# A change to a kernel

A Trainium2 kernel in Tile. Each change is traced through the code before it is run; then its result is given, and at the end why.

## The inputs

From the reference program:

~~~python
D_MODEL = 2048
BATCH = 1
SEQ = 256
DEPTH = 2
N_MIXERS = 2
N_HGRN_LAYERS = (DEPTH + N_MIXERS - 1) // N_MIXERS
N_NSA_LAYERS = DEPTH // N_MIXERS
RMS_EPS = 1e-6
HGRN_HEAD_DIM = 128
HGRN_HEADS = D_MODEL // HGRN_HEAD_DIM
HGRN_WIDTH = HGRN_HEADS * HGRN_HEAD_DIM
HGRN_CHUNK = 64
NSA_HEAD_DIM = 128
NSA_HEADS = D_MODEL // NSA_HEAD_DIM
NSA_KV_GROUPS = 4
NSA_HPG = NSA_HEADS // NSA_KV_GROUPS
NSA_WIDTH = NSA_HEADS * NSA_HEAD_DIM
NSA_KV_WIDTH = NSA_KV_GROUPS * NSA_HEAD_DIM
N_BRANCH = 3
CMP_BLOCK = 32
CMP_STRIDE = 16
SEL_BLOCK = 64
N_SELECT = 16
WINDOW = 512
PHI_HIDDEN = 128
Q_BLOCK = 32
NSA_PROJ_SIZES = (NSA_WIDTH,) + (NSA_KV_WIDTH,) * 6 + (NSA_HEADS * N_BRANCH, NSA_WIDTH)
NSA_PROJ = sum(NSA_PROJ_SIZES)
NUM_BUCKETS = 32
MAX_DISTANCE = 128
NEG_INF = -1e30
FORCE_SCORE = 1e9
kernel_name = "hybrid_hgrn2_nsa_interleaved"
_first_inputs = setup_inputs
_narrow_inputs = setup_inputs
~~~

The reference program's inputs, by name, type and shape:

~~~text
x: float32 [1, 256, 2048]
norm_gains: float32 [2, 2048]
final_gain: float32 [2048]
rel_bias: float32 [32, 16]
hgrn_lb: float32 [3, 2048]
hgrn_w_in: float32 [1, 2048, 8192]
hgrn_head_gain: float32 [1, 128]
hgrn_w_out: float32 [1, 2048, 2048]
nsa_w_in: float32 [1, 2048, 7216]
nsa_pe_k: float32 [1, 32, 128]
nsa_pe_v: float32 [1, 32, 128]
nsa_phi_k_w1: float32 [1, 4096, 128]
nsa_phi_k_b1: float32 [1, 128]
nsa_phi_k_w2: float32 [1, 128, 128]
nsa_phi_v_w1: float32 [1, 4096, 128]
nsa_phi_v_b1: float32 [1, 128]
nsa_phi_v_w2: float32 [1, 128, 128]
nsa_w_out: float32 [1, 2048, 2048]
~~~

## The kernel

This version passes the check below. Parts that the changes do not touch are left out, as marked.

~~~python
from contextlib import ExitStack
import concourse.bass as bass
import concourse.tile as tile
from concourse import mybir
from concourse._compat import with_exitstack
from concourse.masks import make_identity
F32 = mybir.dt.float32
F32R = mybir.dt.float32r
I32 = mybir.dt.int32
U32 = mybir.dt.uint32
AF = mybir.ActivationFunctionType
ALU = mybir.AluOpType
AX = mybir.AxisListType
P = 128
D = 2048
S = 256
KT = D // P
NH = 16
HD = 128
G = 4
EPS = 1e-6
NEG = -1e30
PIECE = 1024
RAW_BUFS = 6
SPLIT_BUFS = 4
LOAD_AHEAD = 8
SPLIT_AHEAD = 4
BIAS_BUFS = 2
HEAD = 4
CMP_BLOCK = 32
CMP_STRIDE = 16
NCMP = (S - CMP_BLOCK) // CMP_STRIDE + 1
QSCALE = HD ** -0.5
BUCKETS = 32
T5_LO = [0, 1, 2, 3, 4, 5, 6, 7, 8, 9, 10, 11, 12, 13, 14, 15]
T5_LO += [min(n for n in range(16, 129) if n ** 16 >= 16 ** 16 * 8 ** k) for k in range(16)]
C_Q, C_KC, C_VC, C_KS, C_VS, C_KW, C_VW, C_GATE, C_Z = 0, 2048, 2560, 3072, 3584, 4096, 4608, 5120, 5168
@with_exitstack
def kernel_body(ctx: ExitStack, tc: tile.TileContext, x, norm_gains, final_gain, rel_bias,
# ... lines 40 to 44 left out
    w_in1, w_out1, w_in2, w_out2 = hgrn_w_in[0], hgrn_w_out[0], nsa_w_in[0], nsa_w_out[0]
    const = ctx.enter_context(tc.tile_pool(name="const", bufs=1))
    dram = ctx.enter_context(tc.tile_pool(name="dram", bufs=1, space=bass.MemoryType.DRAM))
    raws = ctx.enter_context(tc.tile_pool(name="raws", bufs=RAW_BUFS))
    splits = ctx.enter_context(tc.tile_pool(name="splits", bufs=SPLIT_BUFS))
    psm = ctx.enter_context(tc.tile_pool(name="psm", bufs=4, space=bass.MemoryType.PSUM))
    psa = ctx.enter_context(tc.tile_pool(name="psa", bufs=4, space=bass.MemoryType.PSUM))
    ypool = ctx.enter_context(tc.tile_pool(name="ypool", bufs=1))
    ctx.enter_context(tc.manual_schedule())
    def main_bank():
        return psm.tile([P, 512], F32, tag="main", name="mainps")
    def aux_bank():
        return psa.tile([P, 512], F32, tag="aux", name="auxps")
    gn = const.tile([32, P], F32, name="gn")
    nc.scalar.dma_start(gn, norm_gains.rearrange("a (h d) -> (a h) d", d=P))
    ident = const.tile([P, P], F32, name="ident")
    make_identity(nc, ident)
    nc.scalar.activation(ident[:, 0:1], ident[:, 0:1], AF.Identity)
    mhalf = const.tile([P, 8], F32, name="mhalf")
    nc.gpsimd.memset(mhalf, -0.5)
    def rstd_of(dst, ssq, n):
        nc.gpsimd.tensor_scalar(dst, ssq, 1.0 / n, EPS, op0=ALU.mult, op1=ALU.add)
        nc.gpsimd.tensor_tensor(dst, dst, mhalf[:, :dst.shape[-1]], op=ALU.pow)
    def bcast_rows(dst, scaled, rstd):
        yield
        tp = aux_bank()
        for tt in range(2):
            nc.tensor.transpose(tp[:, tt * P:(tt + 1) * P], rstd[:, tt:tt + 1].to_broadcast([P, P]), ident)
        yield
        nc.vector.tensor_copy(dst, tp[:, :S])
        nc.vector.tensor_scalar(scaled, tp[:, :S], QSCALE, None, op0=ALU.mult)
# ... lines 76 to 79 left out
    def per_piece(ncols):
        return max(1, PIECE // ncols)
    def add_own(load, fn, done=None, see=None):
        plan.append((dict(load=load, fn=fn, done=done, before=None, see=see), None, bool(done)))
    def add_chunk(w, c0, ncols, kind, src, done=None, before=None, late=False, extra=None, cuts=None, take=None):
        n = max(1, PIECE // ncols)
        if cuts is None:
            cuts = [list(range(k, min(k + n, KT))) for k in range(0, KT, n)]
        ch = dict(w=w, c0=c0, n=ncols, kind=kind, src=src, done=done, before=before, late=late, take=take)
        for i, kts in enumerate(cuts):
            plan.append((ch, kts, i == len(cuts) - 1))
            for more in (extra or {}).get(i, ()):
                more()
    def add_halves(w, c0, src, done, extra=None):
        for a in range(2):
            own = {i - 4 * a: m for i, m in (extra or {}).items() if i // 4 == a}
            add_chunk(w, c0 + 256 * a, 256, "t", src, lambda ps, a=a: done(a, ps), extra=own)
    def emit_load(i):
        ch, kts, _ = plan[i]
        raw = raws.tile([P, PIECE], F32, tag="raw", name="raw")
        if ch is None or "load" in ch:
            (kts if ch is None else ch["load"])(raw)
            return raw
        n = ch["n"]
        nc.sync.dma_start(raw[:, :len(kts) * n].rearrange("p (k c) -> p k c", c=n),
                          ch["w"][kts[0] * P:(kts[-1] + 1) * P, ch["c0"]:ch["c0"] + n]
                          .rearrange("(k p) c -> p k c", p=P))
        return raw
    def emit_hi(i):
        ch, kts, _ = plan[i]
        raw = loaded.pop(i)
        if ch is None:
            return None
        m = PIECE if kts is None else len(kts) * ch["n"]
        hi = splits.tile([P, PIECE], F32R, tag="hi", name="hi")
        nc.scalar.copy(hi[:, :m], raw[:, :m])
        return raw, hi
    def emit_lo(i):
# ... lines 118 to 121 left out
        raw, hi = parts[i]
        lo = splits.tile([P, PIECE], F32R, tag="lo", name="lo")
# ... lines 124 to 129 left out
    def mm3(dst, ah, al, bh, bl, first, last):
        for n, (a, b) in enumerate(((ah, bh), (ah, bl), (al, bh))):
            nc.tensor.matmul(dst, a, b, start=first and n == 0, stop=last and n == 2, skip_group_check=True)
    def emit_products(i, between=None):
# ... lines 134 to 149 left out
        def feature_major(f, k, hv, lv):
            fs, ps = slice(f * P, (f + 1) * P), ch["ps"][f]
            nc.tensor.matmul(ps, hv[:, fs], xx[:, k].rearrange("p a t -> p (a t)"), start=k == 0, stop=False,
                             skip_group_check=True)
            nc.tensor.matmul(ps[:, S:], lv[:, fs], xh[:, k], start=False, stop=k == KT - 1, skip_group_check=True)
        def token_major(k, hv, lv, tts):
            for tt in tts:
                ts = slice(tt * P, (tt + 1) * P)
                mm3(ch["ps"][tt], ah[:, k, ts], al[:, k, ts], hv, lv, k == 0 and (tt == 0 or not ch["one"]),
                    k == KT - 1)
        hv, lv = parts.pop(i)
        if ch["late"] and kts[0] * n >= PIECE:
            ch["held"] += [(k, hv[:, j], lv[:, j]) for j, k in enumerate(kts)]
            if last:
                for tt in range(2):
                    for k, h, l in ch["held"]:
                        token_major(k, h, l, (tt,))
                    ch["late"](tt, ch["ps"][tt])
            return
        if ch["kind"] == "t":
            for f in range(n // P):
                for j, k in enumerate(kts):
                    feature_major(f, k, hv[:, j], lv[:, j])
                if f == 1 and between:
                    between()
            return
        for j, k in enumerate(kts):
            token_major(k, hv[:, j], lv[:, j], (0, 1))
    def run(gen, delay=0):
        def late():
            for _ in range(2 * delay):
                yield
            yield from gen
        steps.append(late())
    def advance():
        for g in list(steps):
            try:
                next(g)
            except StopIteration:
                steps.remove(g)
    def drain():
        while steps:
            advance()
    def beyond(i, ahead):
        while ahead > 0 and i < len(plan):
            ahead -= plan[i][0] is not None
            i += 1
        return i
    def prefetch(i, ahead):
        n = len(plan)
        while state["hi"] < beyond(i, ahead):
            parts[state["hi"]] = emit_hi(state["hi"])
            state["hi"] += 1
        while state["lo"] < beyond(i, ahead - 1):
            emit_lo(state["lo"])
            state["lo"] += 1
        while state["load"] < min(n, i + LOAD_AHEAD, state["lo"] + RAW_BUFS):
            loaded[state["load"]] = emit_load(state["load"])
            state["load"] += 1
    def start_piece(i):
        while state["hi"] <= min(i, len(plan) - 1):
            j = state["hi"]
            ch, kts, _ = plan[j]
            starting = ch and ch["before"]
            if starting and j:
                ch["before"](kts)
            prefetch(j, 1)
            while state["lo"] <= j:
                emit_lo(state["lo"])
                state["lo"] += 1
            if starting and not j:
                ch["before"](kts)
            prefetch(j, 0)
    def flush():
        start_piece(1)
        finished = None
        for i, (ch, kts, last) in enumerate(plan):
            starting = ch is not None and ch["before"]
            if ch is not None:
                if finished:
# ... lines 230 to 234 left out
            if ch is None:
                continue
            emit_products(i, (lambda: start_piece(i + 2)) if starting else None)
            if last and ch.get("take"):
                ch["take"](ch["ps"])
            if last and ch["done"]:
                finished = lambda ch=ch: ch["done"](ch.get("ps"))
            advance()
    x1_dram = dram.tile([S, D], F32, name="x1_dram")
    bias_dram = dram.tile([NH, 384], F32, name="bias_dram")
    ctxs = {n: ExitStack() for n in ("xg", "fk", "start")}
    xgp = ctxs["xg"].enter_context(tc.tile_pool(name="xgp", bufs=1))
    xx = xgp.tile([P, KT, 2, S], F32R, name="xx")
    xh, xl = xx[:, :, 0], xx[:, :, 1]
    fkp = ctxs["fk"].enter_context(tc.tile_pool(name="fkp", bufs=1))
    yh = ypool.tile([P, KT, S], F32R, name="yh")
    yl = ypool.tile([P, KT, S], F32R, name="yl")
    rstd0 = const.tile([P, 2], F32, name="rstd0")
    rstd1 = const.tile([P, 2], F32, name="rstd1")
    rbc = const.tile([P, S], F32, name="rbc")
    rbcq = const.tile([P, S], F32, name="rbcq")
    pcol = const.tile([P, 2, P], F32, name="pcol")
    gcol = const.tile([P, 32], F32, name="gcol")
    lb = const.tile([P, NH], F32, name="lb")
    oml = const.tile([P, NH], F32, name="oml")
    masks = const.tile([P, 6, 32], U32, name="masks")
    rowmask = const.tile([P, 1], F32, name="rowmask")
    rb2 = rbc[:, None, :].to_broadcast([P, 2, S])
    rbq2 = rbcq[:, None, :].to_broadcast([P, 2, S])
    pair = lambda ap: ap.rearrange("p (a t) -> p a t", a=2)
    hgain = pcol[:, 0, 48:49]
    def gather(ps, outs):
        outs = [o[:, a * S:(a + 1) * S] for o in outs for a in range(2)]
        for p, o in zip(ps, outs):
            nc.scalar.copy(o, p[:, S:])
        for p, o in zip(ps, outs):
            nc.vector.tensor_add(o, p[:, :S], o)
    flat = lambda ap: ap.rearrange("p a t -> p (a t)")
    sp = ctxs["start"].enter_context(tc.tile_pool(name="start", bufs=1))
    xt = sp.tile([P, 2, D], F32, name="xt")
    zeros = sp.tile([P, P], F32, name="zeros")
    nc.vector.memset(zeros, 0.0)
    ssqp = sp.tile([P, 2, 4], F32, name="ssqp")
    ssq = sp.tile([P, 2], F32, name="ssq")
    junk = sp.tile([P, 512], F32, name="junk")
    def load_x(c):
        cs = slice(c * 256, (c + 1) * 256)
        nc.sync.dma_start(xt[:, :, cs], x_rows[:, cs].rearrange("(t p) c -> p t c", p=P))
    def split_x(kts):
        if kts[0] % 2:
            return
        c = kts[0] // 2
        tps = [aux_bank() for _ in range(2)] if c == 0 else [aux_bank()] * 2
        tps = [tps[0][:, :S], tps[1][:, S:]]
        for i in range(2):
# ... lines 290 to 295 left out
        for i in range(2):
            k = 2 * c + i
            nc.vector.scalar_tensor_tensor(xl[:, k, :], tps[i], gcol[:, k:k + 1], xh[:, k, :].bitcast(F32),
                                           op0=ALU.mult, op1=ALU.subtract)
    def norm_x():
        for _ in range(3):
            yield
        for c in range(4):
            for tt in range(2):
                nc.scalar.activation(junk, xt[:, tt, c * 512:(c + 1) * 512], AF.Square,
                                     accum_out=ssqp[:, tt, c:c + 1])
                yield
                yield
        nc.vector.reduce_sum(ssq, ssqp, axis=AX.X)
        rstd_of(rstd0, ssq, D)
    prow = sp.tile([P, 2, P], F32, name="prow")
    brow = const.tile([NH, 384], F32, name="brow")
    rb = sp.tile([BUCKETS, NH], F32, name="rb")
    def load_parameters():
        nc.gpsimd.dma_start(prow[0:48, 0, :], hgrn_lb.rearrange("a (h d) -> (a h) d", d=HD))
        nc.gpsimd.dma_start(prow[48:49, 0, :], hgrn_head_gain)
        nc.gpsimd.dma_start(prow[49:50, 0, :], phi_k_b1)
        nc.gpsimd.dma_start(prow[50:51, 0, :], phi_v_b1)
        nc.gpsimd.dma_start(prow[0:32, 1, :], nsa_pe_k[0])
        nc.gpsimd.dma_start(prow[32:64, 1, :], nsa_pe_v[0])
        nc.gpsimd.dma_start(rb, rel_bias)
    def setup():
        si = sp.tile([P, 32], I32, name="si")
        ti = sp.tile([P, 32], I32, name="ti")
        nc.gpsimd.iota(si, pattern=[[0, 32]], base=0, channel_multiplier=1)
        nc.gpsimd.iota(ti, pattern=[[1, 32]], base=0, channel_multiplier=0)
        pidx = sp.tile([P, 1], F32, name="pidx")
        nc.gpsimd.iota(pidx, pattern=[[0, 1]], base=0, channel_multiplier=1, allow_small_or_imprecise_dtypes=True)
        thr = sp.tile([P, 7, 32], F32, name="thr")
        for l in range(7):
            nc.gpsimd.memset(thr[:, l], float(2 ** l // 2))
        bk = sp.tile([BUCKETS, 256], F32, name="bk")
        for b in range(BUCKETS):
            n0, n1 = T5_LO[b], (T5_LO[b + 1] if b + 1 < BUCKETS else 256)
            nc.gpsimd.memset(bk[:, n0:n1], float(b))
        nc.gpsimd.memset(brow, NEG)
# ... lines 337 to 339 left out
        xi = sp.tile([P, 32], I32, name="xi")
        nc.vector.tensor_tensor(xi, si, ti, op=ALU.bitwise_xor)
        nc.vector.tensor_scalar(rowmask, pidx, float(CMP_BLOCK - 1), None, op0=ALU.is_ge)
        oneh = sp.tile([BUCKETS, 256], F32, name="oneh")
        nc.vector.tensor_scalar(oneh, bk, pidx[:BUCKETS], None, op0=ALU.is_equal)
        gt = sp.tile([P, 32], F32, name="gt")
        nc.vector.tensor_tensor(gt, ti, si, op=ALU.is_ge)
        xf = sp.tile([P, 32], F32, name="xf")
# ... lines 348 to 351 left out
        cg = sp.tile([P, 7, 32], F32, name="cg")
        nc.vector.tensor_tensor(cg, xf[:, None, :].to_broadcast([P, 7, 32]), thr, op=ALU.is_ge)
        nc.vector.tensor_mul(cg, cg, gt[:, None, :].to_broadcast([P, 7, 32]))
        mf = sp.tile([P, 6, 32], F32, name="mf")
        nc.vector.tensor_sub(mf, cg[:, 0:6], cg[:, 1:7])
# ... lines 357 to 363 left out
        yield
        nc.vector.tensor_copy(pcol.rearrange("p a b -> p (a b)"), pp[:, :2 * P])
        nc.vector.tensor_copy(brow[:, HD - 1:HD - 1 + 256], pp[:NH, 256:512])
        yield
        lb3 = pcol[:, 0, 0:48].rearrange("p (a h) -> p a h", a=3)
        lbm = sp.tile([P, NH], F32, name="lbm")
        lbe = sp.tile([P, 3, NH], F32, name="lbe")
        nc.vector.tensor_max(lbm, lb3[:, 0], lb3[:, 1])
        nc.vector.tensor_max(lbm, lbm, lb3[:, 2])
        nc.vector.tensor_sub(lbe, lb3, lbm[:, None, :].to_broadcast([P, 3, NH]))
        yield
        nc.scalar.activation(lbe, lbe, AF.Exp)
        lbs = sp.tile([P, NH], F32, name="lbs")
# ... lines 377 to 380 left out
        nc.vector.tensor_mul(lb, lbe[:, 0], lbs)
        nc.vector.tensor_scalar(oml, lb, -1.0, 1.0, op0=ALU.mult, op1=ALU.add)
    def store_bias():
        nc.gpsimd.dma_start(bias_dram, brow)
        yield
    HG = {}
    def f_take(a, ps):
        HG["F", a] = fkp.tile([P, 512], F32, tag=f"Fg{a}", name="Fg")
        HG["K", a] = fkp.tile([P, 512], F32, tag=f"Kg{a}", name="Kg")
        gather(ps, [HG["K", a]])
    def f_of(s, a):
# ... lines 392 to 399 left out
        for h in range(2):
            hs = slice(h * S, (h + 1) * S)
            c = 4 * s + 2 * a + h
            nc.vector.tensor_scalar(Fg[:, hs], Fg[:, hs], oml[:, c:c + 1], lb[:, c:c + 1], op0=ALU.mult, op1=ALU.add)
            nc.vector.tensor_scalar(Kg[:, hs], Kg[:, hs], oml[:, c:c + 1], None, op0=ALU.mult)
    def q_of(a, ps):
        HG["Q", a] = HG["pool"].tile([P, 2, 512], F32, tag=f"QQ{a}", name="QQ")
        q = HG["Q", a][:, 0]
        gather(ps, [q])
        nc.vector.tensor_mul(pair(q), pair(q), rbq2)
    def v_done(ps):
        vt = HG["pool"].tile([P, 2, 512], F32, tag="vt", name="vt")
        for tt in range(2):
            nc.scalar.activation(vt[:, tt], ps[tt], AF.Copy, scale=rstd0[:, tt:tt + 1])
        HG["v"] = vt
    def z_done(ps):
        sz = HG["pool"].tile([P, 2, 512], F32, tag="sz", name="sz")
        for tt in range(2):
            nc.scalar.activation(sz[:, tt], ps[tt], AF.Silu, scale=rstd0[:, tt:tt + 1])
        HG["z"] = sz
    def scores_of(a):
# ... lines 421 to 423 left out
        TT = pool.tile([P, 512], F32, tag=f"TT{a}", name="TT")
        QL = pool.tile([P, 2, 512], F32, tag=f"QL{a}", name="QL")
        KL = pool.tile([P, 2, 512], F32, tag=f"KL{a}", name="KL")
# ... lines 427 to 429 left out
        def to_next(h, src, dst):
            n = 512 // (2 * h)
            Tv = chain["T"].rearrange("p (n two) -> p n two", two=2)
            for x, y, half in ((src[0], dst[0], 1), (src[1], dst[1], 0)):
                xv, yv = (z.rearrange("p (n two h) -> p n two h", two=2, h=h) for z in (x, y))
                nc.vector.tensor_mul(yv[:, :, half], xv[:, :, half],
                                     Tv[:, :, 1 - half:2 - half].to_broadcast([P, n, h]))
                if src is not dst:
                    nc.scalar.copy(yv[:, :, 1 - half], xv[:, :, 1 - half])
# ... lines 439 to 443 left out
        def small_tiles(dst, q, k, cols=32):
            for j in range(4):
                for b in range(4):
                    cs = slice(j * P + 32 * b, j * P + 32 * b + 32)
                    qs = q[:, cs] if cols == 32 else QQ[:, 0:2, cs]
                    nc.tensor.matmul(dst[32 * b:32 * b + 32, j] if cols == 32 else dst[32 * b:32 * b + 32, :, j],
                                     k[:, cs], qs, start=True, stop=True, tile_position=(0, 32 * b))
        def lev_bank():
            return aux_bank().rearrange("p (l j t) -> p l j t", l=4, j=4)
        def pick(levels, bank):
            for n, i in enumerate(levels):
                nc.vector.copy_predicated(S32, masks[:, i, None, :].to_broadcast([P, 4, 32]), bank[:, n])
        nc.vector.tensor_mul(Q1, QQ[:, 0], Fg)
        yield
# ... lines 458 to 498 left out
        to_next(32, sets[2], sets[2])
        HG["far", a] = Q5, K5, lambda: to_next(64, sets[2], sets[2])
        if a == 1:
            yield
            yield
            yield from far_of()
    def far_of():
# ... lines 506 to 522 left out
        for a in range(2):
            ST = HG["ST", a]
# ... lines 525 to 527 left out
    def mix_of(s, a):
# ... lines 529 to 539 left out
        oss = hg.tile([P, 4], F32, tag="oss", name="oss")
        rs = hg.tile([P, 4], F32, tag="rs", name="rs")
        y = hg.tile([P, 2, 2, P], F32, tag=f"y{a}", name="y")
# ... lines 543 to 549 left out
        for tt in range(2):
            for hh in range(2):
                nc.vector.scalar_tensor_tensor(y[:, tt, hh], ov[:, tt, hh], rs[:, 2 * tt + hh:2 * tt + hh + 1],
                                               sz[:, tt, (2 * a + hh) * P:(2 * a + hh + 1) * P],
                                               op0=ALU.mult, op1=ALU.mult)
        yield
        yield
# ... lines 557 to 565 left out
        yield
        nc.vector.scalar_tensor_tensor(dl, yt, hgain, dh.bitcast(F32), op0=ALU.mult, op1=ALU.subtract)
    def open_hg():
        drain()
        ctxs.pop("start").close()
        ctxs["hg"] = ExitStack()
        HG["pool"] = ctxs["hg"].enter_context(tc.tile_pool(name="hg", bufs=1))
        for a in range(2):
            HG["ST", a] = HG["pool"].tile([P, 2, 3, P], F32, name=f"ST{a}")
            nc.gpsimd.memset(HG["ST", a], 0.0)
            HG["S32", a] = HG["pool"].tile([P, 4, 32], F32, name=f"S32{a}")
            nc.gpsimd.memset(HG["S32", a], 0.0)
    X = (xh, xl)
    for s in range(4):
        def on_f(a, ps, s=s):
            f_take(a, ps)
            run(f_of(s, a))
        def on_first(ps):
            open_hg()
            run(bcast_rows(rbc, rbcq, rstd0), 1)
            for a in range(2):
                run(f_of(0, a), 2 + a)
            run(store_bias(), 8)
        def on_q(a, ps):
            q_of(a, ps)
            run(scores_of(a), a)
        def on_z(ps, s=s):
            z_done(ps)
            run(mix_of(s, 0))
            run(mix_of(s, 1), 1)
        if s == 0:
            add_chunk(w_in1, 2048, 512, "t", X, on_first, before=split_x,
                      cuts=[[0], [1]] + [[k, k + 1] for k in range(2, KT, 2)],
                      take=lambda ps: [f_take(a, ps[2 * a:2 * a + 2]) for a in range(2)])
        else:
            add_halves(w_in1, 2048 + 512 * s, X, on_f)
        add_halves(w_in1, 512 * s, X, on_q)
        add_chunk(w_in1, 4096 + 512 * s, 512, "n", X, v_done)
        add_chunk(w_in1, 6144 + 512 * s, 512, "n", X, on_z)
    ssq1 = const.tile([P, 2, 4], F32, name="ssq1")
    ssum = const.tile([P, 2], F32, name="ssum")
    tok = lambda ap, c0, n: ap[:, c0:c0 + n].rearrange("(t p) c -> p t c", p=P)
    res = {}
    def residual(name, ap, c0, n):
        return lambda: plan.append((None, residual_load(name, ap, c0, n), False))
    def residual_load(name, ap, c0, n):
        def load(raw):
            res[name] = raw[:, :2 * n].rearrange("p (t c) -> p t c", t=2)
            nc.sync.dma_start(res[name], tok(ap, c0, n))
        return load
    def x1_of(c, ps):
        x1p, xr = ctxs["x1p"], res["x", c]
        x1 = x1p.tile([P, 2, 512], F32, tag="x1", name="x1")
        sq = x1p.tile([P, 512], F32, tag="sq", name="sq")
# ... lines 620 to 636 left out
        yield
        for k, src in zip(ks, srcs):
            nc.vector.scalar_tensor_tensor(xl[:, k, :], src, gcol[:, 16 + k:17 + k], xh[:, k, :].bitcast(F32),
                                           op0=ALU.mult, op1=ALU.subtract)
        yield
        for tt in range(2):
            nc.scalar.activation(sq, x1[:, tt], AF.Square, accum_out=ssq1[:, tt, c:c + 1])
        if c == 3:
            yield
            yield
            nc.vector.reduce_sum(ssum, ssq1, axis=AX.X)
            rstd_of(rstd1, ssum, D)
            yield
            yield
            yield from bcast_rows(rbc, rbcq, rstd1)
    def on_x1(c):
        def done(ps):
            if c == 0:
                drain()
                ctxs.pop("hg").close()
                ctxs.pop("fk").close()
                ctxs["x1c"] = ExitStack()
                ctxs["x1p"] = ctxs["x1c"].enter_context(tc.tile_pool(name="x1p", bufs=2))
            run(x1_of(c, ps))
        return done
    for c in range(4):
        add_chunk(w_out1, 512 * c, 512, "n", (yh, yl), on_x1(c),
                  extra={1: [residual(("x", c - 1), x_rows, 512 * (c - 1), 512)]} if c else None)
    NS = {}
    def open_ns():
        drain()
        ctxs.pop("x1p")
        ctxs.pop("x1c").close()
        ctxs["ns"] = ExitStack()
        NS["p2"] = ctxs["ns"].enter_context(tc.tile_pool(name="ns", bufs=2))
        n1 = ctxs["ns"].enter_context(tc.tile_pool(name="ns1", bufs=1))
        for name, shape in (("K", [P, G, 536]), ("Vs", [P, 2, 512]), ("Vw", [P, 2, 512])):
            NS[name] = [n1.tile(shape, F32R, name=name + part) for part in "hl"]
        NS["gate"] = n1.tile([P, 2, NH, 3], F32, name="gate")
        NS["one"] = n1.tile([P, 1], F32, name="one")
        nc.gpsimd.memset(NS["one"], 1.0)
        scratch = NS["p2"].tile([P, 816], F32, tag="L", name="scratch", bufs=1)
        NS["w2k"], NS["w2v"] = scratch[:, 0:P], scratch[:, P:2 * P]
        NS["abs"] = scratch[:, 256:512]
        NS["pew"] = scratch[:, 644:772]
        NS["hid"], NS["gelu"] = (scratch[:, c0:c0 + 64].rearrange("p (g n) -> p g n", g=G) for c0 in (512, 576))
        NS["bia"] = scratch[:, 640:641]
        nc.gpsimd.memset(NS["hid"][:, :, NCMP:], 0.0)
        for name, shape in (("Vc", [P, 512]), ("pc", [P, 2, 2, P])):
            NS[name] = n1.tile(shape, F32R, name=name)
            nc.gpsimd.memset(NS[name].bitcast(F32), 0.0)
        nc.gpsimd.dma_start(NS["w2k"], phi_k_w2[0])
        nc.gpsimd.dma_start(NS["w2v"], phi_v_w2[0])
    def zs_take(ps):
        if "p2" not in NS:
            open_ns()
        z = NS["p2"].tile([P, 2, S], F32, tag="zs", name="zs")
        gather(ps, [flat(z)])
        return z
    def kc_done(name):
        def done(a, ps):
            z = zs_take(ps)
            nc.vector.tensor_mul(z, z, rb2)
            NS["kz", a] = z
            if a == 1:
                run(compress(name, [NS["kz", 0], z]))
        return done
    def compress(name, kz):
        kk = NS["kk"] = NS["p2"].tile([P, 16, P], F32R, tag="kk", name="kk", bufs=1)
        by_position = lambda part, j: kk[:, :, 64 * part + 32 * j:64 * part + 32 * j + 32].rearrange("p q m -> p m q")
        srcs = [(j, flat(kz[j]).rearrange("p (m q) -> p m q", q=16)) for j in range(2)]
        yield
        for j, src in srcs:
            nc.scalar.copy(by_position(0, j), src)
        yield
        yield
        for j, src in srcs:
            nc.vector.tensor_sub(by_position(1, j), src, by_position(0, j).bitcast(F32))
    def compress_products(name, i):
        def products(wh, wl):
            if i == 0:
                NS[name, "ps"] = aux_bank()
            kk = NS["kk"]
            parts_ = [t.rearrange("p (a q c) -> p a q c", a=2, q=4) for t in (wh, wl)]
            for q in range(4):
                for n, w in enumerate(parts_):
                    nc.tensor.matmul(NS[name, "ps"][:, :256], kk[:, 4 * i + q, :], w[:, :, q, :],
                                     start=i == 0 and q == 0 and n == 0, stop=i == 3 and q == 3 and n == 1,
                                     skip_group_check=True)
        return products
    def embedding(pe0, i):
        def see(raw):
            w, acc = raw.rearrange("p (a q c) -> p a q c", a=2, q=4), NS["pew"]
            pe = pcol[:, 1, pe0 + 4 * i:pe0 + 4 * i + 4]
            pe = bass.AP(tensor=pe.tensor, offset=pe.offset, ap=[list(pe.ap[0]), [16, 2], [1, 4], [0, P]])
            nc.gpsimd.tensor_tensor(w, w, pe, op=ALU.mult)
            for n in (512, 256, 128):
                nc.gpsimd.tensor_tensor(raw[:, :n], raw[:, :n], raw[:, n:2 * n], op=ALU.add)
            if i == 0:
                nc.gpsimd.tensor_copy(acc, raw[:, :P])
            else:
                nc.gpsimd.tensor_tensor(acc, acc, raw[:, :P], op=ALU.add)
        return see
    def phi(name, b1, finish):
        ab = NS[name, "ps"]
        abs_, hid_all, bia = NS["abs"], NS["hid"], NS["bia"]
        hid, t1 = hid_all[:, :, :NCMP], NS["gelu"][:, :, :NCMP]
        nc.scalar.copy(abs_, ab[:, :256])
        yield
        abt = aux_bank()
        for a in range(2):
            nc.tensor.transpose(abt[:, a * P:(a + 1) * P], abs_[:, a * P:(a + 1) * P], ident)
        nc.tensor.matmul(abt[:, 256:257], NS["pew"], NS["one"], start=True, stop=True)
        yield
        nc.vector.tensor_add(bia, b1, abt[:, 256:257])
        av, al, bv, bl = (abt[:, 64 * n:64 * n + 64].rearrange("p (g m) -> p g m", g=G) for n in range(4))
        nc.vector.tensor_scalar(hid, av[:, :, :NCMP], bia, None, op0=ALU.add)
        nc.vector.tensor_add(hid, hid, al[:, :, :NCMP])
        nc.vector.tensor_add(hid, hid, bv[:, :, 1:])
        nc.vector.tensor_add(hid, hid, bl[:, :, 1:])
        nc.vector.tensor_mul(t1, hid, hid)
        nc.vector.tensor_scalar(t1, t1, 0.044715, 1.0, op0=ALU.mult, op1=ALU.add)
        nc.vector.tensor_mul(t1, t1, hid)
        yield
        yield
        nc.scalar.activation(t1, t1, AF.Sigmoid, scale=1.5957691216057308)
        yield
        yield
        nc.vector.tensor_mul(hid, hid, t1)
        yield
        cp = aux_bank()
        finish(cp, hid_all)
    def split_of(src, hi, lo, col=None, apart=2):
        for s_, h in zip(src, hi):
            if col is None:
                nc.scalar.copy(h, s_)
            else:
                nc.scalar.activation(h, s_, AF.Copy, scale=col[0])
                col = col[1:] + col[:1]
        for _ in range(apart):
            yield
        for s_, h, l in zip(src, hi, lo):
            if col is None:
                nc.vector.tensor_sub(l, s_, h.bitcast(F32))
            else:
                nc.vector.scalar_tensor_tensor(l, s_, col[0], h.bitcast(F32), op0=ALU.mult, op1=ALU.subtract)
                col = col[1:] + col[:1]
    def finish_k(cp, hid):
        n = NCMP + 1
        nc.tensor.matmul(cp[:, :G * n], NS["w2k"], hid.rearrange("p g n -> p (g n)"), start=True, stop=True)
        cp = cp[:, :G * n].rearrange("p (g n) -> p g n", g=G)
        run(split_of([cp, cp[:, :, 0:8]], *([t[:, :, 264:280], t[:, :, 0:8]] for t in NS["K"])))
    def finish_v(cp, hid):
        for g in range(G):
            nc.tensor.matmul(cp[:NCMP, g * P:(g + 1) * P], hid[:, g, :NCMP], NS["w2v"], start=True, stop=True)
        v, cp = NS["Vc"], cp[:NCMP]
        nc.scalar.copy(v[0:NCMP], cp)
        nc.scalar.copy(v[32:32 + NCMP], cp)
        nc.vector.tensor_sub(v[64:64 + NCMP], cp, v[0:NCMP].bitcast(F32))
    def k_done(off):
        def done(a, ps):
            z = zs_take(ps)
            nc.vector.tensor_mul(z, z, rb2)
            run(split_of([z], *([t[:, 2 * a:2 * a + 2, off:off + 256]] for t in NS["K"])))
        return done
    def vs_done(ps):
        run(split_of(ps, *([t[:, tt] for tt in range(2)] for t in NS["Vs"]),
                     [rstd1[:, tt:tt + 1] for tt in range(2)], apart=0))
        NS["values"] = True
    def vw_done(j):
        n = 280 if j == 0 else 232
        def done(ps):
            gate = NS["gate"]
            run(split_of([p[:, :n] for p in ps], *([t[:, tt, 280 * j:280 * j + n] for tt in range(2)] for t in NS["Vw"]),
                         [rstd1[:, tt:tt + 1] for tt in range(2)], apart=0))
            if j == 1:
                for tt in range(2):
                    nc.scalar.activation(gate[:, tt].rearrange("p h c -> p (h c)"), ps[tt][:, 232:280], AF.Sigmoid,
                                         scale=rstd1[:, tt:tt + 1])
                NS["bias"] = {}
                for a in range(2):
                    get_bias(0, a)
                nc.vector.tensor_scalar(gate[:, 0, :, 0], gate[:, 0, :, 0], rowmask, None, op0=ALU.mult)
        return done
    def q_done1(g):
        def done(a, ps):
            q = zs_take(ps)
            nc.vector.tensor_mul(q, q, rbq2)
            run(q_split(g, a, q))
            if g == 0 and a == 1:
                for n in range(G):
                    run(attend(n), HEAD * G * n + 13)
        return done
    def q_split(g, a, q):
        yield
        NS["q", g, a] = [NS["p2"].tile([P, 2, S], F32R, tag="q" + part, name="q" + part, bufs=3) for part in "hl"]
        yield from split_of([q], *([t] for t in NS["q", g, a]))
    def get_bias(g, a):
        b = NS["p2"].tile([P, 2, S], F32, tag="bias", name="bias", bufs=BIAS_BUFS)
        src = bias_dram[4 * g + 2 * a:4 * g + 2 * a + 2, :]
        nc.gpsimd.dma_start(b, bass.AP(tensor=src.tensor, offset=src.offset, ap=[[1, P], [384, 2], [1, S]]))
        NS["bias"][a] = b
    def attend(g):
# ... lines 840 to 843 left out
        def logits(h):
            b0, b1, b2 = aux_bank(), aux_bank(), aux_bank()
            ks = [t[:, g] for t in NS["K"]]
            first = [bass.AP(tensor=k.tensor, offset=k.offset, ap=[list(k.ap[0]), [280, 2], [1, 136]]) for k in ks]
            for tt, dst, (kh, kl) in ((0, b0[:, 0:272], first), (1, b1[:, 0:272], [k[:, 8:280] for k in ks]),
                                      (1, b2[:, 0:256], [k[:, 280:536] for k in ks])):
                qh, ql = (t[:, h % 2, tt * P:(tt + 1) * P] for t in NS["q", g, h // 2])
                mm3(dst, qh, ql, kh, kl, True, True)
            l = ns.tile([P, 816], F32, tag="L", name="L", bufs=1)
            mx = ns.tile([P, 6], F32, tag="mx", name="mx")
            sm = ns.tile([P, 6], F32, tag="sm", name="sm")
            bi = bias[h // 2][:, h % 2]
            bi = bass.AP(tensor=bi.tensor, offset=bi.offset + S - 1, ap=[list(bi.ap[0]), [-1, S]])
            nc.gpsimd.memset(l[:, 263:288], 0.0)
            prt = ((1, b0[:, 8:136], bi[:, 128:256], l[:, 0:128]),
                   (0, b0[:, 0:7], bi[:, 159:256:16], l[:, 256:263]),
                   (2, b0[:, 136:264], bi[:, 128:256], l[:, 128:256]),
                   (4, b1[:, 0:256], bi, l[:, 304:560]),
                   (3, b1[:, 256:271], bi[:, 31:256:16], l[:, 288:303]),
                   (5, b2[:, 0:256], bi, l[:, 560:816]))
            L[h] = l, sm, prt, mx
        def biased(h):
            l, sm, prt, mx = L[h]
            for i, lg, b, dst in prt:
                nc.vector.tensor_tensor_reduce(out=dst, in0=lg, in1=b, op0=ALU.add, op1=ALU.max, scale=1.0,
                                               scalar=-3e38, accum_out=mx[:, i:i + 1])
            nc.vector.tensor_scalar(mx, mx, -1.0, None, op0=ALU.mult)
        def exps(h):
            l, sm, prt, mx = L[h]
            for i, lg, b, dst in prt:
                nc.scalar.activation(dst, dst, AF.Exp, bias=mx[:, i:i + 1], accum_out=sm[:, i:i + 1])
        def weigh(h):
            l, sm, prt, _ = L[h]
            sm3 = sm.rearrange("p (t c) -> p t c", t=2)
            nc.vector.reciprocal(sm, sm)
            nc.vector.tensor_mul(sm3, sm3, gate[:, :, 4 * g + h, :])
            for i, lg, b, dst in prt:
                if i in (4, 5):
                    nc.scalar.activation(dst, dst, AF.Copy, scale=sm[:, i:i + 1])
                else:
                    nc.vector.tensor_scalar(dst, dst, sm[:, i:i + 1], None, op0=ALU.mult)
        def transposes(h):
            l, _, _, _ = L.pop(h)
            a, hh = h // 2, h % 2
            if hh == 0:
                pT[a] = [ns.tile([P, 6, 2, P], F32R, tag="p" + part, name="p" + part, bufs=1) for part in "hl"]
            t1, t2 = aux_bank(), aux_bank()
            for i, c0 in enumerate((0, 128, 304, 432)):
                nc.tensor.transpose(t1[:, i * P:(i + 1) * P], l[:, c0:c0 + P], ident)
            for i, c0 in enumerate((560, 688)):
                nc.tensor.transpose(t2[:, i * P:(i + 1) * P], l[:, c0:c0 + P], ident)
            nc.tensor.transpose(t2[:47, 256:384], l[:, 256:303], ident)
            L["t", h] = t1, t2
        def evacuate(h):
# ... lines 898 to 902 left out
            pc = NS["pc"][:, hh]
            for n, (t, ks) in enumerate(srcs):
                nc.scalar.copy(ph[:, ks, hh, :], t)
                for tt in range(2 - 2 * n):
                    nc.scalar.copy(pc[64:64 + NCMP, tt], t2[32 * tt:32 * tt + NCMP, 256:384])
            for n, (t, ks) in enumerate(srcs):
                nc.vector.tensor_sub(pl[:, ks, hh, :], t, ph[:, ks, hh, :].bitcast(F32))
                if n == 0:
# ... lines 911 to 914 left out
        def values(a, half):
            if half == 0:
                pT["o"] = aux_bank()
                if a == 0:
                    if g == 0:
                        NS["ot"] = ns.tile([P, 2, 1024], F32, tag="kk", name="ot", bufs=1)
# ... lines 921 to 925 left out
            Vs, Vw, Vc = NS["Vs"], NS["Vw"], NS["Vc"]
            blocks = ((Vs, 0, 0), (Vw, 0, 1)) if half == 0 else ((Vs, 0, 2), (Vs, 1, 3), (Vw, 0, 4), (Vw, 1, 5))
            dst = o[:, half * S:(half + 1) * S]
            for n, (v, st, i) in enumerate(blocks):
                mm3(dst, *(t[:, st, gs] for t in v), *(t[:, i].rearrange("p h t -> p (h t)") for t in pT[a]),
                    half == 0 and n == 0, False)
            nc.tensor.matmul(dst, Vc[:79, gs], NS["pc"][:79, :, half], start=False, stop=True, skip_group_check=True)
        def values_out(a):
            o = pT["o"]
            nc.scalar.copy(pT["ot"][:, 2 * a:2 * a + 2], o.rearrange("p (t h c) -> p h t c", t=2, h=2))
            NS["out", g, a] = True
        turns = {}
        def at(slot, after, f, *a):
            turns.setdefault(2 * slot + after, []).append((f, a))
        for h in range(4):
            at(HEAD * h, 1, logits, h)
            at(HEAD * h + 1, 0, biased, h)
            at(HEAD * h + 1, 1, exps, h)
            at(HEAD * h + 2, 0, weigh, h)
            at(HEAD * h + 3, 1, transposes, h)
            at(HEAD * h + 3, 1, evacuate, h)
        for a in range(2):
            n = HEAD * (2 * a + 2)
            at(n, 1, values, a, 0)
            at(n + 1, 1, values, a, 1)
            at(n + 2, 0, values_out, a)
        if g + 1 < G:
            for a in range(2):
                at(3 * HEAD + 1, 1, get_bias, g + 1, a)
        for n in range(max(turns) + 1):
            for f, a in turns.get(n, ()):
                f(*a)
            yield
    def z_done1(g):
        def done(a, ps):
            z = zs_take(ps)
            nc.vector.tensor_mul(z, z, rb2)
            NS["z", a] = z
            if a == 1:
                run(gated(g, [NS["z", 0], z]))
        return done
    def gated(g, zs):
        ks = [slice(4 * g + 2 * a, 4 * g + 2 * a + 2) for a in range(2)]
        yield
        for a in range(2):
            nc.scalar.activation(zs[a], zs[a], AF.Silu)
        if g + 1 < G:
            nc.scalar.activation(NS["one"], NS["one"], AF.Exp, scale=0.0)
        yield
        yield
        for a in range(2):
            while ("out", g, a) not in NS:
                yield
            nc.vector.tensor_mul(zs[a], zs[a], NS["o", g][:, a])
            yield
            yield
            nc.scalar.copy(yh[:, ks[a]], zs[a])
            yield
            nc.vector.tensor_sub(yl[:, ks[a]], zs[a], yh[:, ks[a]].bitcast(F32))
    def w1_piece(name, w1, i, b1, pe0, finish):
        wv = w1[0].rearrange("(a q d) c -> d a q c", a=2, d=P)
        def load(raw):
            rv = raw.rearrange("p (a q c) -> p a q c", a=2, q=4)
            for a in range(2):
                nc.sync.dma_start(rv[:, a], wv[:, a, 4 * i:4 * i + 4])
        def done(_):
            run(phi(name, b1, finish))
        return lambda: add_own(load, compress_products(name, i), done if i == 3 else None, embedding(pe0, i))
    kw1 = lambda i: w1_piece("kc", phi_k_w1, i, pcol[:, 0, 49:50], 0, finish_k)
    vw1 = lambda i: w1_piece("vc", phi_v_w1, i, pcol[:, 0, 50:51], 32, finish_v)
    add_halves(w_in2, C_KC, X, kc_done("kc"),
              extra={1: [residual(("x", 3), x_rows, 1536, 512)]})
    add_halves(w_in2, C_VC, X, kc_done("vc"),
              extra={3 + i: [kw1(i)] for i in range(4)})
    add_halves(w_in2, C_KS, X, k_done(8), extra={3 + i: [vw1(i)] for i in range(4)})
    add_halves(w_in2, C_KW, X, k_done(280))
    add_halves(w_in2, C_Q, X, q_done1(0))
    for j in range(2):
        add_chunk(w_in2, C_VW + 280 * j, 280, "n", X, vw_done(j))
    add_chunk(w_in2, C_VS, 512, "n", X, vs_done)
    for kind, g in (("q", 1), ("z", 0), ("q", 2), ("z", 1), ("q", 3), ("z", 2), ("z", 3)):
        if kind == "q":
            add_halves(w_in2, C_Q + 512 * g, X, q_done1(g))
        else:
            add_halves(w_in2, C_Z + 512 * g, X, z_done1(g))
    FN = {}
    def open_fin():
        drain()
        ctxs.pop("ns").close()
        ctxs.pop("xg").close()
        ctxs["fin"] = ExitStack()
        fin = ctxs["fin"].enter_context(tc.tile_pool(name="fin", bufs=1))
        for name, shape in (("x2", [P, 2, D]), ("fg", [P, D]), ("ssq", [P, 2, 4]), ("ss", [P, 2]), ("ms", [P, 2, 3]),
                            ("sq", [P, 512])):
            FN[name] = fin.tile(shape, F32, name="fin_" + name)
        nc.gpsimd.dma_start(FN["fg"], bass.AP(tensor=final_gain.tensor, offset=final_gain.offset,
                                              ap=[[0, P], [1, D]]))
    def x2_of(c, c0, n, ps):
        x2 = FN["x2"][:, :, c0:c0 + n]
        for tt in range(2):
            nc.vector.tensor_add(x2[:, tt], ps[tt], res["x1", c][:, tt])
        yield
        for tt in range(2):
            nc.scalar.activation(FN["sq"][:, :n], x2[:, tt], AF.Square, accum_out=FN["ssq"][:, tt, c:c + 1])
        yield
        for tt in range(2):
            nc.vector.tensor_mul(x2[:, tt], x2[:, tt], FN["fg"][:, c0:c0 + n])
        if c == 3:
            mean_so_far()
    def x2_done(c, c0, n):
        def done(ps):
            if c == 0:
                open_fin()
            run(x2_of(c, c0, n, ps))
        return done
    def finish(tt, ps):
        ms, x2, fg = FN["ms"][:, tt], FN["x2"][:, tt], FN["fg"]
        nc.vector.tensor_add(x2[:, 1792:], ps, res["x1", 4][:, tt])
        nc.vector.tensor_tensor_reduce(out=FN["sq"][:, :256], in0=x2[:, 1792:], in1=x2[:, 1792:], op0=ALU.mult,
                                       op1=ALU.add, scale=1.0 / D, scalar=ms[:, 0:1], accum_out=ms[:, 1:2])
        nc.gpsimd.tensor_tensor(ms[:, 2:3], ms[:, 1:2], mhalf[:, :1], op=ALU.pow)
        rows, rs = out_rows[tt * P:(tt + 1) * P], ms[:, 2:3]
        nc.scalar.activation(x2[:, 0:512], x2[:, 0:512], AF.Copy, scale=rs)
        nc.vector.tensor_scalar(x2[:, 512:1024], x2[:, 512:1024], rs, None, op0=ALU.mult)
        nc.scalar.dma_start(rows[:, 0:512], x2[:, 0:512])
        nc.sync.dma_start(rows[:, 512:1024], x2[:, 512:1024])
        nc.vector.tensor_scalar(x2[:, 1024:1792], x2[:, 1024:1792], rs, None, op0=ALU.mult)
        nc.vector.scalar_tensor_tensor(x2[:, 1792:], x2[:, 1792:], rs, fg[:, 1792:], op0=ALU.mult, op1=ALU.mult)
        nc.sync.dma_start(rows[:, 1024:], x2[:, 1024:])
    def mean_so_far():
        for tt in range(2):
            nc.vector.reduce_sum(FN["ss"][:, tt:tt + 1], FN["ssq"][:, tt], axis=AX.X)
            nc.vector.tensor_scalar(FN["ms"][:, tt, 0:1], FN["ss"][:, tt:tt + 1], 1.0 / D, EPS, op0=ALU.mult, op1=ALU.add)
    cols = [(0, 512), (512, 512), (1024, 512), (1536, 256), (1792, 256)]
    for c, (c0, n) in enumerate(cols):
        last = c == len(cols) - 1
        add_chunk(w_out2, c0, n, "n", (yh, yl), None if last else x2_done(c, c0, n), late=finish if last else False,
                  extra={1: [residual(("x1", c - 1), x1_dram, *cols[c - 1])]} if c else None)
    residual(("x1", 4), x1_dram, *cols[4])()
    nc.gpsimd.memset(prow, 0.0)
    for c in range(8):
        load_x(c)
        for i in ((0, 1) if c == 0 else (c + 1,)):
            if i < RAW_BUFS:
                loaded[i] = emit_load(i)
    state["load"] = RAW_BUFS
    gp = aux_bank()
    def keep_busy(n, m):
        for _ in range(n):
            nc.tensor.matmul(gp[:, 256:256 + P], m, m, start=True, stop=True)
# ... lines 1076 to 1085 left out
_INS = ['x', 'norm_gains', 'final_gain', 'rel_bias', 'hgrn_lb', 'hgrn_w_in', 'hgrn_head_gain', 'hgrn_w_out',
        'nsa_w_in', 'nsa_pe_k', 'nsa_pe_v', 'nsa_phi_k_w1', 'nsa_phi_k_b1', 'nsa_phi_k_w2',
        'nsa_phi_v_w1', 'nsa_phi_v_b1', 'nsa_phi_v_w2', 'nsa_w_out']
_OUTS = [((1, 256, 2048), 'float32')]
def kernel(**inputs):
# ... lines 1091 to 1097 left out
    for name in _INS:
        a = _np.ascontiguousarray(inputs[name])
        arrays[f"in_{name}_dram"] = a
        args.append(nc.dram_tensor(f"in_{name}_dram", a.shape, _mybir.dt.from_np(a.dtype), kind="ExternalInput").ap())
    for i, (shape, dtype) in enumerate(_OUTS):
        dt = _mybir.dt.from_np(_np.dtype(dtype))
        args.append(nc.dram_tensor(f"out_{i}_dram", shape, dt, kind="ExternalOutput").ap())
# ... lines 1105 to 1107 left out
    got = tuple(r.results[0][f"out_{i}_dram"] for i in range(len(_OUTS)))
    return got[0]
~~~

## The check

Each version is built for the chip and then run in the instruction-level simulator with its race detector on. The run must end, and the outputs must be finite and agree with the reference within bounds. A version can fail by a data race, a semaphore race, a deadlock, NaN or inf, wrong values, a read of memory that it has not written, or a refusal by the build. The simulator fills memory that was never written with NaN and refuses most reads of bytes that still belong to an earlier tile. Tile gives a tile its slot at its first write; tiles of one tag take their slots in the order in which the code first writes them, while other ready work may be reordered; a deadlock over slots is found when the kernel is built. The race detector takes semaphore waits and drains, with what follows from them, as order. Queue order serves between TensorE's matmuls and transposes, except in the row-tile case below; on another engine it does not order a compute instruction's write after an earlier compute instruction's read, whatever the distance. It also counts as data races, when nothing orders them, two engines on one PSUM bank and 32-partition quadrant, reads included; two matmuls from different row tiles of one tiling mode into one bank and quadrant; and two Pool instructions in which different Q7 cores both read or both write the same 16 partitions, the cores being counted from each operand's start partition. A wait on an engine's compute instruction covers its earlier compute instructions. Most reads of SBUF or PSUM bytes last written under another tensor's name are refused, padding included.

## Change 1, to the kernel above

~~~diff
--- before.py
+++ after.py
@@ -679,6 +679,9 @@
         NS["w2k"], NS["w2v"] = scratch[:, 0:P], scratch[:, P:2 * P]
         NS["abs"] = scratch[:, 256:512]
         NS["pew"] = scratch[:, 644:772]
+        for n, name in enumerate(("kc", "vc")):
+            NS["dpe", name] = scratch[:, 772 + 16 * n:788 + 16 * n]
+            nc.vector.tensor_sub(NS["dpe", name], pcol[:, 1, 32 * n + 16:32 * n + 32], pcol[:, 1, 32 * n:32 * n + 16])
         NS["hid"], NS["gelu"] = (scratch[:, c0:c0 + 64].rearrange("p (g n) -> p g n", g=G) for c0 in (512, 576))
         NS["bia"] = scratch[:, 640:641]
         nc.gpsimd.memset(NS["hid"][:, :, NCMP:], 0.0)
@@ -693,19 +696,21 @@
         z = NS["p2"].tile([P, 2, S], F32, tag="zs", name="zs")
         gather(ps, [flat(z)])
         return z
-    def kc_done(name):
+    def kc_done(name, pe0):
         def done(a, ps):
             z = zs_take(ps)
             nc.vector.tensor_mul(z, z, rb2)
+            zv = flat(z).rearrange("p (m q) -> p m q", q=16)
+            nc.vector.tensor_add(zv, zv, pcol[:, 1:2, pe0:pe0 + 16].to_broadcast([P, 32, 16]))
             NS["kz", a] = z
             if a == 1:
                 run(compress(name, [NS["kz", 0], z]))
         return done
     def compress(name, kz):
+        yield
         kk = NS["kk"] = NS["p2"].tile([P, 16, P], F32R, tag="kk", name="kk", bufs=1)
         by_position = lambda part, j: kk[:, :, 64 * part + 32 * j:64 * part + 32 * j + 32].rearrange("p q m -> p m q")
         srcs = [(j, flat(kz[j]).rearrange("p (m q) -> p m q", q=16)) for j in range(2)]
-        yield
         for j, src in srcs:
             nc.scalar.copy(by_position(0, j), src)
         yield
@@ -724,18 +729,15 @@
                                      start=i == 0 and q == 0 and n == 0, stop=i == 3 and q == 3 and n == 1,
                                      skip_group_check=True)
         return products
-    def embedding(pe0, i):
+    def embedding(name, i):
         def see(raw):
             w, acc = raw.rearrange("p (a q c) -> p a q c", a=2, q=4), NS["pew"]
-            pe = pcol[:, 1, pe0 + 4 * i:pe0 + 4 * i + 4]
-            pe = bass.AP(tensor=pe.tensor, offset=pe.offset, ap=[list(pe.ap[0]), [16, 2], [1, 4], [0, P]])
-            nc.gpsimd.tensor_tensor(w, w, pe, op=ALU.mult)
-            for n in (512, 256, 128):
-                nc.gpsimd.tensor_tensor(raw[:, :n], raw[:, :n], raw[:, n:2 * n], op=ALU.add)
-            if i == 0:
-                nc.gpsimd.tensor_copy(acc, raw[:, :P])
-            else:
-                nc.gpsimd.tensor_tensor(acc, acc, raw[:, :P], op=ALU.add)
+            for q in range(4):
+                col = NS["dpe", name][:, 4 * i + q:4 * i + q + 1]
+                if i == 0 and q == 0:
+                    nc.vector.tensor_scalar(acc, w[:, 1, q], col, None, op0=ALU.mult)
+                else:
+                    nc.vector.scalar_tensor_tensor(acc, w[:, 1, q], col, acc, op0=ALU.mult, op1=ALU.add)
         return see
     def phi(name, b1, finish):
         ab = NS[name, "ps"]
@@ -982,7 +984,7 @@
             nc.scalar.copy(yh[:, ks[a]], zs[a])
             yield
             nc.vector.tensor_sub(yl[:, ks[a]], zs[a], yh[:, ks[a]].bitcast(F32))
-    def w1_piece(name, w1, i, b1, pe0, finish):
+    def w1_piece(name, w1, i, b1, finish):
         wv = w1[0].rearrange("(a q d) c -> d a q c", a=2, d=P)
         def load(raw):
             rv = raw.rearrange("p (a q c) -> p a q c", a=2, q=4)
@@ -990,15 +992,15 @@
                 nc.sync.dma_start(rv[:, a], wv[:, a, 4 * i:4 * i + 4])
         def done(_):
             run(phi(name, b1, finish))
-        return lambda: add_own(load, compress_products(name, i), done if i == 3 else None, embedding(pe0, i))
-    kw1 = lambda i: w1_piece("kc", phi_k_w1, i, pcol[:, 0, 49:50], 0, finish_k)
-    vw1 = lambda i: w1_piece("vc", phi_v_w1, i, pcol[:, 0, 50:51], 32, finish_v)
-    add_halves(w_in2, C_KC, X, kc_done("kc"),
+        return lambda: add_own(load, compress_products(name, i), done if i == 3 else None, embedding(name, i))
+    kw1 = lambda i: w1_piece("kc", phi_k_w1, i, pcol[:, 0, 49:50], finish_k)
+    vw1 = lambda i: w1_piece("vc", phi_v_w1, i, pcol[:, 0, 50:51], finish_v)
+    add_halves(w_in2, C_KC, X, kc_done("kc", 0),
               extra={1: [residual(("x", 3), x_rows, 1536, 512)]})
-    add_halves(w_in2, C_VC, X, kc_done("vc"),
-              extra={3 + i: [kw1(i)] for i in range(4)})
-    add_halves(w_in2, C_KS, X, k_done(8), extra={3 + i: [vw1(i)] for i in range(4)})
-    add_halves(w_in2, C_KW, X, k_done(280))
+    add_halves(w_in2, C_VC, X, kc_done("vc", 32),
+              extra={n: [kw1(i)] for i, n in enumerate((2, 4, 5, 7))})
+    add_halves(w_in2, C_KS, X, k_done(8), extra={3 * i + 3: [vw1(i)] for i in range(2)})
+    add_halves(w_in2, C_KW, X, k_done(280), extra={3 * i + 1: [vw1(2 + i)] for i in range(2)})
     add_halves(w_in2, C_Q, X, q_done1(0))
     for j in range(2):
         add_chunk(w_in2, C_VW + 280 * j, 280, "n", X, vw_done(j))
~~~

### Trace

1. The hunks in order.
- `open_ns`: two new views `NS["dpe", name]` of the tag "L" tile `scratch`, columns 772:788 and 788:804, written by VectorE from `pcol[:, 1]`.
- `kc_done`: takes `pe0` and adds 16 columns of `pcol` to `z` (tag "zs"). `compress`: the first `yield` moves above `NS["kk"] = ...tile(tag="kk", bufs=1)`.
- `embedding`: the GpSimd work on `raw` is replaced by four VectorE operations per piece, which read `raw` and `dpe` and write `NS["pew"]`.
- `w1_piece`: loses `pe0`.
- Plan: `kw1` pieces follow VC pieces 2, 4, 5, 7; `vw1` pieces follow KS pieces 3, 6 and KW pieces 1, 4.

2. Do the new views overlap others? `scratch` is [P, 816]. `w2k` and `w2v` hold 0:256, `abs` 256:512, `hid` 512:576, `gelu` 576:640, `bia` 640, `pew` 644:772, `dpe` 772:804. The ranges are disjoint and 804 is below 816, so no space is added. `pcol` is written whole in `setup` by `tensor_copy(pcol.rearrange(...), pp[:, :2 * P])`. `dpe` is written inside `open_ns`, which the first `zs_take` calls at KC half 0, ahead of every `kw1` entry. For n = 1 it reads columns 48:64 minus 32:48, the `pe_v` rows loaded into `prow[32:64, 1, :]`.

3. Is the algebra kept? The old bias was the sum over a = 0, 1 and q = 0..15 of w[a, q] times pe[16a + q]; the pattern `[16, 2], [1, 4]` shows that index. Now every token m*16+q of `z` carries pe[q]. `phi` adds `av` (block m against w[0]) and `bv[:, :, 1:]` (block m+1 against w[1]). The first gains pe[q]·w[0, q], as needed. The second gains pe[q]·w[1, q] where pe[16+q]·w[1, q] is needed. `pew` now sums (pe[16+q] − pe[q])·w[1, q], and the matmul with `NS["one"]` sums it over partitions. The totals agree.

4. Operands. `zv` is [P, 32, 16] from 512 columns, and `pcol[:, 1:2, pe0:pe0 + 16]` is [P, 1, 16] broadcast over dim 1. All are fp32 SBUF from partition 0, so no quadrants differ. `w[:, 1, q]` is [P, 128], `col` a [P, 1] fp32 pointer, `acc` [P, 128]. `pew` is written by `tensor_scalar` at i = 0, q = 0 before any accumulate reads it. No `tile_critical` block is printed, so Tile places the semaphores between these VectorE instructions. With the GpSimd block goes its write to `raw`, which had to wait for the split to read `raw`; the new code only reads it, and the slot's release depends on all accessors.

5. Plan positions. With `ncols` 256, n = 4, so each half has four cuts; keys map by `i // 4 == a`. VC order: V0, V1, V2, kw0, V3 (last of half 0), V4, kw1, V5, kw2, V6, V7 (last of half 1), kw3. KS order: S0..S3, vw0, S4, S5, S6, vw1, S7. KW order: W0, W1, vw2, W2, W3, W4, vw3, W5... In the passing plan VC ran V0..V3, kw0, V4, kw1, V5, kw2, V6, kw3, V7, so kw3 came before V7.

6. The deciding lines are partly left out: `flush` 230 to 234, `emit_products` 134 to 149 and `emit_lo`. The printed `if finished:` stands at the head of the next entry with `ch is not None`, above `emit_products(i, ...)`, and one printed `advance()` follows the products.

7. Does kw0, now one entry earlier, find `kk` written? KC half 1 finishes at the head of V0 and runs `compress("kc")`. It needs four `next` calls: the yield, allocation and copies, an empty step, the `tensor_sub`. With only the printed `advance()`, V0, V1 and V2 give three before kw0's products. The helpers count two steps per entry: `range(2 * delay)` in `run` and `2 * slot + after` in `at`. That count implies a second `advance()` per entry in the omitted lines, which gives six steps before kw0. This check leans on the constant, not on a printed call. With one step per entry the low half of `kk` would be read unwritten.

8. Which `kk` does kw3 read? V7 is last, so `finished` is `kc_done("vc")` for a = 1, called at the head of the kw3 entry, and it runs `compress("vc")`. `compress_products` reads `kk = NS["kk"]` when it is traced. With the old generator the first `next` would rebind `NS["kk"]` to a new, unwritten tile. The moved `yield` consumes that step: one `advance()` at the head of kw3 only reaches the yield, the products use the kc tile, and the `advance()` after them allocates the vc tile and issues its copies. The single "kk" slot is then released by kw3's matmuls, which precede the copies in the code, so no cycle forms.

9. Tag "zs", two slots: kc0, kc1, vc0, vc1, ks0. vc0 is written at the head of V4, after `compress("kc")` has read both kc tiles. ks0 is taken at the head of vw0, after S0..S3, by which time `compress("vc")` has finished with vc0. vw0's products see a complete `kk` on either count: at least five steps have passed.

10. Does the vc accumulation overwrite `pew` before `phi("kc")` reads it? kw3's `done` runs at the head of S0. Step one copies `abs_`; step two issues `matmul(abt[:, 256:257], NS["pew"], ...)`, by the end of S1 at the latest. `see` for vw0 may run early through `prefetch`; the printed loop calls `start_piece(i + 2)` only for starting chunks and the other calls are omitted. vw0 lies four entries after S0. In the passing plan kw3's `done` ran at V7 and vw0 lay five entries later. A look-ahead of four entries less one for the `lo` stage reaches vw0 at S2, after the read. The margin is thin, yet it holds on the two-step count.

11. PSUM tag "aux", four slots. The kc bank lives from kw0 to the copy at S0. `abt` and `cp` follow; the vc bank lives from vw0 to W5. Three are live at most, as nothing else printed takes aux banks before `attend`. No other matmul with `start=True` writes the accumulation tile, which owns its bank.

12. Does the later `phi("vc")` collide with tag "L" (`bufs=1`)? vw3's `done` runs at W5; `phi` has eight yields and then `finish_v` reads `w2v` and `hid`, within W5, W6, W7, Q0, Q1 at two steps each. `attend(0)` starts after Q7 with delay 13, so `l` is first written long after the last read of `scratch`, and `Vc` is written before `values`.

13. Weighing. The values are preserved by step 3, and no certain fault appears in the printed lines. The riskiest new access is kw3's read of `NS["kk"]` in the same entry that starts `compress("vc")`; the `yield` moved to the top of `compress` closes it. Next come the completeness of `kk` at kw0 and the reuse of `pew`, which depend on the pace of `advance()` and would show as an unwritten read or wrong values. The forecast is a pass.

Verdict before the run: it passes the check (chance of passing: 72 in 100).

### Result

The version passed the check. It also gave the right result on a Trainium2 chip.

## Why change 1 passed

A near version read memory that it had not written, or went out of bounds:

~~~text
RuntimeError: Attempt to read data for sbuf tensor kk_5715 (id: 710) accessed memory that's potentially conflicting with
  - kk_5454 (line 710, id: 674)
~~~

From that version to this one:

~~~diff
--- before.py
+++ after.py
@@ -708,8 +708,8 @@
         return done
     def compress(name, kz):
+        yield
         kk = NS["kk"] = NS["p2"].tile([P, 16, P], F32R, tag="kk", name="kk", bufs=1)
         by_position = lambda part, j: kk[:, :, 64 * part + 32 * j:64 * part + 32 * j + 32].rearrange("p q m -> p m q")
         srcs = [(j, flat(kz[j]).rearrange("p (m q) -> p m q", q=16)) for j in range(2)]
-        yield
         for j, src in srcs:
             nc.scalar.copy(by_position(0, j), src)
~~~

The riskiest place is the new plan order. `kw1` piece 3 now follows the last cut of the `C_VC` chunk, so `kc_done("vc", 32)` starts `compress("vc")` just before that piece's products are traced. `compress_products` reads `kk = NS["kk"]` at trace time, and tag "kk" has `bufs=1`. With `yield` as the first line of `compress`, the first `next` does nothing; `NS["kk"]` still names the kc tile while its last matmuls are issued, and the vc tile is bound and written only at a later `advance()`.

In the near version the line `kk = NS["kk"] = NS["p2"].tile(...)` stood above the `yield`, so the first `next` rebound the name to a tile not yet written. The message shows a read of `kk_5715` on bytes still held by `kk_5454`; the reader is likely the `matmul` on `kk[:, 4 * i + q, :]` with i = 3. The rule comes from the code and the check: a Python name is resolved when the instruction is traced, and most reads of bytes last written under another tile's name are refused. The original kernel had the same order in `compress`, but there `kw1` piece 3 came before the last `C_VC` cut. The changed version also gave the right result on the chip.

The trace in hindsight. Step 8 decided it: it named the rebinding of `NS["kk"]` at kw3 and the moved `yield`, the fault the near version shows. One count is false: step 12 says "`phi` has eight yields"; it has seven, so `finish_v` is issued at the eighth `next`, still inside the stated span. Steps 7, 8, 10 and 12 rested on a second `advance()` in the left-out lines of `flush`, and step 10 also on a guessed look-ahead for `see`. The near version's message fits an `advance()` between `finished` and the products. The pass settles the doubts on `kk` at kw0 and on the reuse of `pew`.

To carry over. When plan entries of a generator-driven Tile kernel are reordered around a single-slot tile held under a shared name, check at which `next` the name is rebound and first written against the entry that traces the old tile's last read.
